# Two-layer modulated block: bidirectional state-space mixer, then gated grouped attention

A Trainium2 kernel in Tile, and a series of changes to it. Each change is traced through the code, then its result is given.

The kernel is unrolled in Python: `xstat` and `wstat` issue PE matmuls on weights that SP loads into `raw` tiles, and `split` turns each tile into two F32R parts on ACT and DVE, so that three products stand for one. Between groups of matmuls they call `tick()`, and generators handed to `spawn` issue the work that follows each projection. In the attention phase `k_seq`, `v1_gen`, `q_gen` and `z_gen` prepare keys, values, queries and gates, and `head_gen` computes scores, softmax and the product in `po`. PSUM banks are counted in Python by `live` and `kept_bank` against `MM = 5`. Tile supplies slots and semaphores, and `in_order` chains the instructions of one engine in the order in which the code issues them.

## The inputs

The reference program's inputs, by name, type and shape:

~~~text
x_prompt: float32 [1, 128, 2048]
x_sample: float32 [1, 256, 2048]
state_l0_ssm_fwd: float32 [1, 32, 64, 128]
state_l0_ssm_bwd: float32 [1, 32, 64, 128]
cache_l1_k: float32 [1, 128, 4, 128]
cache_l1_v: float32 [1, 128, 4, 128]
c: float32 [1, 2048]
c_ctx: float32 [2048]
mod_w0: float32 [2048, 6144]
mod_b0: float32 [6144]
norm_pre0: float32 [2048]
norm_post0: float32 [2048]
l0_w_in: float32 [2048, 12352]
l0_v_gain: float32 [2048]
l0_w_s: float32 [16, 128, 128]
l0_b_s: float32 [16, 128]
l0_conv_w: float32 [5, 4096]
l0_conv_b: float32 [4096]
l0_dt_bias: float32 [2, 32]
l0_a_log: float32 [2, 32]
l0_d_skip: float32 [2, 32]
l0_ssm_norm: float32 [2048]
l0_w_out: float32 [4096, 2048]
mod_w1: float32 [2048, 6144]
mod_b1: float32 [6144]
norm_pre1: float32 [2048]
norm_post1: float32 [2048]
l1_w_in: float32 [2048, 5120]
l1_q_norm: float32 [128]
l1_k_norm: float32 [128]
l1_w_out: float32 [2048, 2048]
~~~

## The kernel

This version passes the check below. Parts that the changes do not touch are left out, as marked.

~~~python
from contextlib import ExitStack
import numpy as np
import concourse.bass as bass
import concourse.tile as tile
from concourse import mybir
F32 = mybir.dt.float32
F32R = mybir.dt.float32r
AF = mybir.ActivationFunctionType
ALU = mybir.AluOpType
AX = mybir.AxisListType
PS = bass.MemoryType.PSUM
D = 2048
P = 128
NT = 3
T = NT * P
KC = D // P
EPS = 1e-6
PADW = 2 + P + 2 + 2 * P + 2
UNIT = 1024
RIM = 48
MM = 5
NR = 3
NS = 4
LAT = 0.12
LAT_PE = 0.2
BIG = 2.0 ** 100
TINY = 1.2e-38
SLACK = -2.3
ET = mybir.EngineType
RING = 6
SIDE = {1: (0, 2), 2: (0, 3), 3: (0, 3), 4: (2, 3), 5: (2, 3), 6: (2, 3), 7: (2, 3)}
KEEP = (ET.PE, ET.Activation, ET.DVE, ET.Pool, ET.SP)
class Clock:
    def __init__(self):
        self.at = dict.fromkeys(("PE", "V", "S", "G", "SP", "DMA"), 1.5)
        self.ready, self.used = {}, {}
        self.slots, self.since = {}, {}
    @staticmethod
    def keys(ap):
        lo = ap.offset
        hi = lo + sum((n - 1) * st for st, n in list(ap.ap)[1:])
        return [(ap.name, b) for b in range(lo // 128, hi // 128 + 1)]
    def tile(self, pool, tag, bufs, t):
        now = [x for x in self.slots.get((pool, tag), [])]
        if len(now) == bufs:
            old = min(now, key=lambda x: self.free(x))
            now.remove(old)
            self.since[t.name] = self.free(old)
        self.slots[pool, tag] = now + [t.name]
        return t
    def free(self, name):
        return max([0.0] + [self.used.get((name, b), 0.0) for b in range(64)]
                   + [self.ready.get((name, b), (0.0,))[0] for b in range(64)])
    def when(self, *aps, e=None):
        t = 0.0
        for ap in aps:
            for k in self.keys(ap):
                end, by = self.ready.get(k, (0.0, e))
                t = max(t, end if by == e else end + (LAT_PE if by == "PE" else LAT))
        return t
    def last(self, ap, e=None):
        return max([self.when(ap, e=e)] + [self.used.get(k, 0.0) for k in self.keys(ap)])
    @staticmethod
    def size(ap):
        n = 1
        for _, m in list(ap.ap)[1:]:
            n *= m
        return n
# ... lines 69 to 109 left out
class Slots:
    def __init__(self, pool, name, bufs, clock):
        self.pool, self.name, self.bufs, self.clock = pool, name, bufs, clock
    def tile(self, shape, dtype, name, bufs=None):
        t = self.pool.tile(shape, dtype, name=name, **({} if bufs is None else {"bufs": bufs}))
        return self.clock.tile(self.name, name, bufs or self.bufs, t)
class Timed:
    def __init__(self, engine, name, clock):
        self.engine, self.name, self.clock = engine, name, clock
    def __getattr__(self, op):
        f = getattr(self.engine, op)
        def call(*a, **kw):
            i = f(*a, **kw)
            self.clock.note(self.name, op, a, kw)
            return i
        return call
class Pairs:
    def __init__(self, pool):
        self.pool, self.tiles = pool, {}
    def add(self, j):
        if j // 2 not in self.tiles:
            self.tiles[j // 2] = self.pool.tile([P, 2, T], F32R, name=f"r{j // 2}")
    def __getitem__(self, at):
        return self.tiles[at[1] // 2][(at[0], at[1] % 2) + tuple(at[2:])]
def build(tc, A, O):
    nc = tc.nc
    clock = Clock()
    V, S, G, PE, SP = (Timed(e, n, clock) for e, n in (
        (nc.vector, "V"), (nc.scalar, "S"), (nc.gpsimd, "G"), (nc.tensor, "PE"), (nc.sync, "SP")))
    BF16 = mybir.dt.bfloat16
    with ExitStack() as ctx:
        def pool(name, bufs=1, space=None, st=ctx, **kw):
            if space is not None:
                kw["space"] = space
            return Slots(st.enter_context(tc.tile_pool(name=name, bufs=bufs, **kw)), name, bufs, clock)
        const = pool("const")
        edge = pool("edge", 1, side="right")
        edge.tile([P, 120], F32, name="edge")
# ... lines 148 to 158 left out
        def spawn(g):
            gens.append([g, 0.0])
# ... lines 161 to 174 left out
        def until(cond):
            n = 0
            while not cond():
                if not tick():
                    clock.at["PE"] += 0.2
                n += 1
                assert n < 2000
        def drain():
            until(lambda: not gens)
        def has(*f):
            return all(x in flags for x in f)
        def bank():
            until(lambda: live[0] + kept_bank[0] < MM)
            return any_bank()
        def any_bank():
            live[0] += 1
            return mm.tile([P, 512], F32, name="mm")
        def free():
            live[0] -= 1
        def smt():
            until(lambda: sm_free)
            sm_free.remove(min(sm_free))
            return sm.tile([P, 512], F32, name="sm")
        def take():
            while not sm_free or min(sm_free) > clock.at["PE"] + SLACK:
                yield
            return smt()
        def give(ps):
            sm_free.append(clock.last(ps))
        plan = []
        def planned(kind, arr, idx):
            for i in idx:
                plan.append((kind, arr, i))
        state = {"dma": 0, "pre": 0, "next": 0, "ring": 0, "raws": 0, "ahead": RING}
        held = {}
        late = []
        def split(r, h, l):
            S.activation(h, r, AF.Copy)
            V.tensor_sub(l, r, h.bitcast(F32))
        def loads(i):
            while state["dma"] < len(plan):
# ... lines 216 to 222 left out
                else:
# ... lines 224 to 226 left out
                    r = raws.tile([P, UNIT], F32, name="raw")
# ... lines 228 to 234 left out
        def slots(kind):
            if kind != "w":
                ks = kept[kind]
                n = len(ks) - (2 if kind == "k" else 0)
                if 0 <= n < 6:
                    if n % 3 == 0:
                        name = ("hH", "hL", "aH", "aL")[n // 3 + (2 if kind == "k" else 0)]
                        kept[kind, "buf"] = (ah["pool"] if name == "aH" else acts).tile(
# ... lines 243 to 246 left out
            h = spl.tile([P, UNIT], F32R, name="wh")
            l = spl.tile([P, UNIT], F32R, name="wl")
# ... lines 249 to 271 left out
        def unit(want="w"):
# ... lines 273 to 279 left out
            return held.pop(i)
        def wstat(ps, xh, xl, k0=0):
            for uu in range(k0 // 8, 2):
                _, h, l = unit()
                hv = h.rearrange("p (k c) -> p k c", k=8)
                lv = l.rearrange("p (k c) -> p k c", k=8)
                for kk in range(8):
# ... lines 287 to 290 left out
                    tick()
        def xstat(pss, xh, xl, tiles=(0, 1, 2), k0=0, k1=KC, again=None):
            for k in range(k0, k1):
                if k % 2 == 0 or k == k0:
                    if again:
                        h, l = kept[again][k // 2]
                        advance(state["next"] - 1)
                    else:
                        h, l = unit()[1:]
                    hv = h.rearrange("p (k c) -> p k c", k=2)
                    lv = l.rearrange("p (k c) -> p k c", k=2)
                kk = k % 2
                for t in tiles:
                    ts = slice(t * P, (t + 1) * P)
                    PE.matmul(pss[t], xh[:, k, ts], hv[:, kk], start=k == 0, stop=False)
                    PE.matmul(pss[t], xh[:, k, ts], lv[:, kk], start=False, stop=False)
                    PE.matmul(pss[t], xl[:, k, ts], hv[:, kk], start=False, stop=k == KC - 1)
                    tick()
# ... lines 309 to 311 left out
        def mixed(arr, idx, extra, every):
            for n, i in enumerate(idx):
                plan.append(("w", arr, i))
                for _ in range(int((n + 1) * every) - int(n * every)):
                    if extra:
                        plan.append(("m",) + extra.pop(0))
# ... lines 318 to 320 left out
        def job(what, kind, arr, idx):
            jobs[len(plan)] = what
            planned(kind, arr, [idx])
        def job_half(n=[0]):
            g, i = half[n[0]]
            n[0] += 1
            job(("half", g, i), "w", "win0", base[g] + 2 * i)
# ... lines 328 to 342 left out
        def plan_group(g, b):
            for i in range(4):
                planned("w", "win0", range(b + 2 * i + ((g, i) in half), b + 2 * i + 2))
# ... lines 346 to 368 left out
        cT = const.tile([P, KC, 2], F32, name="cT")
        SP.dma_start(out=cT, in_=A["cond"])
        scol = const.tile([P, KC, 2], F32, name="scol")
        sel = const.tile([P, 2], F32, name="sel")
        vec = const.tile([P, 12, KC], F32, name="vec")
        cm = const.tile([P, 4, P], F32, name="cm")
# ... lines 375 to 379 left out
        nhalf = const.tile([P, 4], F32, name="nhalf")
        G.memset(nhalf, -0.5)
        modA = [const.tile([P, KC, 2], F32, name=f"modA{l}") for l in range(2)]
        modB = [const.tile([P, KC, 2], F32, name=f"modB{l}") for l in range(2)]
        gcol = const.tile([P, 2, KC], F32, name="gcol")
        acc = const.tile([P, 2, 512], F32, name="acc")
        const.tile([P, RIM], F32, name="rim")
# ... lines 387 to 389 left out
        hH = acts.tile([P, KC, T], F32R, name="hH")
        hL = acts.tile([P, KC, T], F32R, name="hL")
        stx = ExitStack()
        px = pool("px", 1, st=stx, side="right")
        x0 = px.tile([P, NT, D], F32, name="x0")
        early = acts.tile([P, 6, UNIT], F32, name="aL")
# ... lines 396 to 401 left out
        def bc(ap, shape):
            return ap.to_broadcast(shape)
        def rstd(src, n, k=1, eps=EPS):
            t = small.tile([P, 4], F32, name="rs_t")
            r = small.tile([P, 4], F32, name="rs_r")
            V.tensor_scalar(t[:, :k], src, 1.0 / n, eps, op0=ALU.mult, op1=ALU.add)
            G.tensor_tensor(r[:, :k], t[:, :k], nhalf[:, :k], op=ALU.pow)
            return r
        def total(s):
            sr = small.tile([P, 1], F32, name="sr")
            V.tensor_reduce(sr, s, AX.X, ALU.add)
            return rstd(sr, D)
        def cols(n):
            return slice(n * 512, (n + 1) * 512)
# ... lines 416 to 418 left out
        def fold_mod(layer, j, n, sh, scl):
            b = modb[layer]
            V.tensor_tensor(modB[layer][:, j:j + n], sh, bc(b[:, 0, j:j + n].unsqueeze(2), [P, n, 2]), op=ALU.add)
            m = modA[layer][:, j:j + n]
            V.tensor_tensor(m, scl, bc(b[:, 1, j:j + n].unsqueeze(2), [P, n, 2]), op=ALU.add)
            V.scalar_tensor_tensor(m, m, 1.0, bc(npre[layer][:, j:j + n].unsqueeze(2), [P, n, 2]),
                                   op0=ALU.add, op1=ALU.mult)
        def mod_done(layer, blk):
# ... lines 427 to 434 left out
            mr = small.tile([P, 256], F32, name="mr", bufs=1)
# ... lines 436 to 451 left out
            if blk == 11:
# ... lines 453 to 455 left out
                g = small.tile([32, P], F32, name="mr", bufs=1)
# ... lines 457 to 479 left out
        convw = pd.tile([P, 32, 6], F32, name="convw")
        st = ExitStack()
        p0 = pool("p0", 1, st=st)
        xT = p0.tile([P, KC, T], F32, name="xT")
        sc = p0.tile([P, KC, 32], F32, name="sc")
        V.memset(sc, 0.0)
        V.tensor_copy(sc[:, :, 0:2], scol)
        def x_in(t):
            x = x0[:, t]
            if t == 1:
                bs = p0.tile([P, 4, 6], F32, name="bs")
                for q in range(4):
                    V.bn_stats(bs[:, q], x[:, cols(q)])
                ba = small.tile([P, 2], F32, name="ba")
# ... lines 494 to 496 left out
            else:
                ss = small.tile([P, 4], F32, name="ss")
                jk = p0.tile([P, 512], BF16, name="junk")
# ... lines 500 to 514 left out
        def mod_cols(b, rb):
# ... lines 516 to 521 left out
            hb = p0.tile([P, 2, T], F32, name="hb", bufs=1)
# ... lines 523 to 528 left out
            split(hb, hH[:, js], hL[:, js])
        def one(o, wh, wl, k, stop):
            PE.matmul(o, wh, hH[:, k], start=k == 0, stop=False)
            PE.matmul(o, wh, hL[:, k], start=False, stop=False)
            PE.matmul(o, wl, hH[:, k], start=False, stop=stop)
        rows = []
        late_pool = []
        def row(j):
            if not rows:
# ... lines 538 to 541 left out
                rows.extend(late_pool[0].tile([P, 2, T], F32, name=f"r{j}") for j in range(KC // 2))
# ... lines 543 to 548 left out
        def pump():
            while state["dma"] < len(plan):
# ... lines 551 to 559 left out
                else:
# ... lines 561 to 563 left out
                    r = raws.tile([P, UNIT], F32, name="raw")
                SP.dma_start(out=r, in_=A[arr][idx])
                held[n] = [r, None, None]
                state["dma"] += 1
        def product(o, wh, wl, k, stop):
            return k, (wh, wl), lambda: one(o, wh, wl, k, stop)
        def close_w():
            open_w[0] -= 1
        def weights(n):
# ... lines 573 to 578 left out
            h = spl.tile([P, UNIT], F32R, name="wh")
            l = spl.tile([P, UNIT], F32R, name="wl")
# ... lines 581 to 593 left out
            else:
# ... lines 595 to 597 left out
                def begin():
                    o.append(smt())
                def later(k):
                    return k, (hv[:, k], lv[:, k]), lambda: one(o[0][:, :T], hv[:, k], lv[:, k], k, k == 7)
                def end():
                    part[what[1:]] = row((12, 8, 6)[what[1] - 1] + what[2])
                    S.activation(part[what[1:]], o[0][:, :T], AF.Copy)
                    give(o[0])
                    close_w()
# ... lines 607 to 621 left out
        def mod_pair(two):
# ... lines 623 to 633 left out
            if u == 6:
                rb[b] = p0.tile([P, 512], F32, name="rb", bufs=1)
                S.activation(rb[b], ps, AF.Copy)
                give(ps)
        state["pre"] = phase
# ... lines 639 to 641 left out
        dth = p0.tile([P, KC, 64], F32R, name="dth")
        dtl = p0.tile([P, KC, 64], F32R, name="dtl")
        first, dt_ps = None, None
        while mod_at or w_at or rb or any(queue.values()):
# ... lines 646 to 651 left out
            elif rb:
                todo.append((clock.when(rb[min(rb)], e="PE"), 0, "rb"))
            if mod_at and mod_at[1] in held and (jobs[mod_at[0]][2] < 6 or not rb):
                todo.append((clock.when(*[held[n][0] for n in mod_at[:2]], e="PE"), 1, "mod"))
            if w_at and w_at[0] in held and open_w[0] < NS - 1 and first:
                todo.append((clock.when(held[w_at[0]][0], e="S") + 0.3, -1, "w"))
            if not w_at and open_w[0] + state["pre"] - phase < NS - 1 and state["pre"] in held:
                todo.append((clock.when(held[state["pre"]][0], e="S") - 0.3, -1, "pre"))
            for rank, kind in ((2, "part"), (3, "half")):
# ... lines 661 to 667 left out
            if what == "x":
                x_transpose(*xts.pop(0))
                if not xts:
                    stx.close()
                    wide = pool("wide", 1, st=stx, side="right").tile([P, 6, UNIT], F32, name="wide")
# ... lines 673 to 675 left out
            elif what == "rb":
# ... lines 677 to 679 left out
                if b == 1:
                    SP.dma_start(out=convw, in_=A["convw"])
            elif what == "mod":
                mod_pair([mod_at.pop(0), mod_at.pop(0)])
            elif what == "w":
                weights(w_at.pop(0))
            elif what == "pre":
                u = held[state["pre"]]
                u[1:] = slots("w")
                split(*u)
                state["raws"] -= 1
                state["pre"] += 1
            else:
                k, _, put = queue[what].pop(0)
                put()
                while queue[what] and queue[what][0][0] is None:
                    queue[what].pop(0)[2]()
                if what == "part" and k == KC - 1 and not queue["part"]:
                    for i in range(4):
                        part[0, i] = row(2 + i)
                        if i % 2:
                            V.tensor_copy(part[0, i], first[i][:, :T])
                        else:
                            S.activation(part[0, i], first[i][:, :T], AF.Copy)
                        free()
        assert len(part) == len(half) + 4 and not held.keys() & set(range(phase))
        state["next"] = phase
        st.close()
# ... lines 708 to 711 left out
        aL = acts.tile([P, KC, T], F32R, name="aL")
        yb = pv0.tile([P, NT, 512], F32, name="v0")
        st = ExitStack()
        pw = pool("pw", 1, st=st)
        cumT = pd.tile([64, T], F32, name="cumT")
        bj = pd.tile([P, NT, 64], F32, name="bj")
        wdt = pd.tile([P, NT, 64], F32, name="wdt")
        ec = pd.tile([P, NT, 64], F32, name="ec")
        tot = pd.tile([P, NT, 64], F32, name="tot")
        dsk2 = pd.tile([P, 2, 32], F32, name="dsk2")
        dsk = pd.tile([P, 32], F32, name="dsk")
        arow = pd.tile([P, 64], F32, name="arow")
        dtb = pd.tile([64, 1], F32, name="dtb")
# ... lines 725 to 727 left out
        xpad = [pw.tile([P, PADW], F32, name=f"xpad{i}") for i in range(2)]
        for xp in xpad:
            G.memset(xp, 0.0)
        CW = PADW - 4
        def dt_gen():
            V.tensor_tensor(dsk, dsk2[:, 0], dsk2[:, 1], op=ALU.add)
            S.activation(arow, arow, AF.Exp)
            w = pw.tile([64, 4, T], F32, name="EE", bufs=2)
            z, e, u, lg = (w[:, i] for i in range(4))
            w = pw.tile([P, 4, NT, 64], F32, name="EE", bufs=2)
            dtt, da, cum, dm = (w[:, i] for i in range(4))
            eq = pw.tile([64, T], F32, name="tmp", bufs=1)
# ... lines 740 to 760 left out
            for t in range(NT):
                PE.transpose(ps[:, t * 64:(t + 1) * 64], z[:, t * P:(t + 1) * P], ident[0:64, 0:64])
            S.activation(dtt, ps[:, :NT * 64].rearrange("p (a b) -> p a b", a=NT), AF.Copy)
            give(ps)
            V.scalar_tensor_tensor(da, dtt, -1.0, bc(arow.unsqueeze(1), [P, NT, 64]), op0=ALU.mult, op1=ALU.mult)
# ... lines 766 to 779 left out
            for t in range(NT):
                PE.transpose(ps[0:64, t * P:(t + 1) * P], cum[:, t], ident)
            S.activation(cumT, ps[0:64, :T], AF.Copy)
            give(ps)
            SP.dma_start(out=cum_d, in_=cumT)
            flags.add("cum")
            S.activation(wdt, wdt, AF.Exp)
# ... lines 787 to 796 left out
        def conv_gen(g, i, ps):
# ... lines 798 to 805 left out
            for o, cs in ((2, slice(0, P)), (4 + P, slice(P, T))):
# ... lines 807 to 811 left out
                else:
                    S.activation(dst, ps[:, cs], AF.Copy)
            if g > 0:
                free()
            c = pw.tile([P, CW], F32, name="cv", bufs=2)
# ... lines 817 to 822 left out
            yield c
            in_row = g % 2 == 1 and (g < 7 or i < 2)
            before = (6, i) if g == 7 and i > 1 else (5, i + 2) if g == 7 else (g - 2, i)
            while before[0] >= 0 and ("cs", *before) not in flags:
                yield
            if in_row:
                o = row((14 if g == 7 else 12) + i)
            elif i < 2:
                if g not in cs01:
                    cs01[g] = pw.tile([P, 2, T], F32, name="cs01", bufs=1)
                o = cs01[g][:, i]
            else:
                o = pw.tile([P, T], F32, name=f"cs{i}", bufs=1)
# ... lines 836 to 844 left out
        def zs_gen(q, pss):
            yield
            while q > 0 and ("zfree", 2 * q - 1) not in flags:
                yield
            zp = pw.tile([P, NT, 512], F32, name="zs", bufs=1)
# ... lines 850 to 857 left out
        def decay_gen():
# ... lines 859 to 862 left out
            def load(n):
                if n < 32:
                    cbs[n] = pw.tile([P, 2, NT, P], F32, name="cb", bufs=4)
                    SP.dma_start(out=cbs[n].rearrange("p d a b -> p d (a b)"), in_=src[n].partition_broadcast(P))
            def mask(n):
                if n < 32:
                    for d in range(2):
                        G.affine_select(cbs[n][:, d], cbs[n][:, d], [[0, NT], [(1, -1)[d], P]], ALU.is_ge, -BIG,
                                        0, (-1, 1)[d])
            def add(n):
                E = Et[n // 4][:, :, n % 4]
                V.tensor_tensor(E, E, cbs.pop(n)[:, 1], op=ALU.add)
                if n % 4 == 3:
                    flags.add(("Eok", n // 4))
# ... lines 877 to 883 left out
            for n in range(32):
                g, h = n // 4, n % 4
                if h == 0:
                    while g > 1 and ("E", g - 2, 2) not in flags:
                        yield
                    Et[g] = pw.tile([P, NT, 4, P], F32, name="EE", bufs=2)
# ... lines 890 to 899 left out
            add(31)
        busy = set()
        def ssd_gen():
            for g in range(8):
# ... lines 904 to 907 left out
                hm = pw.tile([P, 2, 256], F32, name="hm", bufs=1)
                xb = pw.tile([P, NT, T], F32, name="xb", bufs=1)
                yield (cs[0], cs[1], cs[2])
                for t in range(NT):
                    ps = yield from take()
                    for i in range(3):
                        PE.transpose(ps[:, i * P:(i + 1) * P], cs[i][:, t * P:(t + 1) * P], ident)
                    S.activation(xb[:, t], ps[:, :T], AF.Copy, scale=0.5)
                    give(ps)
                h0 = pw.tile([P, 2, 256], F32, name="h0", bufs=1)
                SP.dma_start(out=h0, in_=A["h0"][g])
                flags.update((("cs", g, 0), ("cs", g, 1)))
                while "dt" not in flags:
                    yield
                def xh(t):
                    return xb[:, t, 0:256].rearrange("p (h c) -> p h c", h=4)
                def xwt(t, d):
                    xw = pw.tile([P, 4, 64], F32, name=f"xw{d}", bufs=1)
                    G.tensor_tensor(xw, xh(t), bc(wdt[:, t, (hs, hb)[d]].unsqueeze(2), [P, 4, 64]), op=ALU.mult)
                    return xw.rearrange("p h c -> p (h c)")
                while g > 1 and ("gated", g - 2) not in flags:
                    yield
                M, ys = {}, {}
                def mk_m(t):
# ... lines 932 to 937 left out
                    M[t] = pw.tile([P, 4, P], F32, name="M", bufs=1)
# ... lines 939 to 949 left out
                def off(t):
                    Cf = cs[3][:, t * P:(t + 1) * P]
                    yield hm
                    po = yield from take()
                    PE.matmul(po[:, 0:256], Cf, h0[:, 0] if t == 1 else hm[:, 0], start=True, stop=True)
                    PE.matmul(po[:, 256:512], Cf, hm[:, 1] if t == 1 else h0[:, 1], start=True, stop=True)
                    tmp = pw.tile([P, 2, 256], F32, name="tmp", bufs=1)
                    V.tensor_tensor(tmp.rearrange("p d (h c) -> p d h c", h=4),
                                    po.rearrange("p (d h c) -> p d h c", d=2, h=4),
                                    bc(ec[:, t].rearrange("p (d h) -> p d h", d=2)[:, :, hs].unsqueeze(3),
                                       [P, 2, 4, 64]), op=ALU.mult)
                    give(po)
                    V.tensor_tensor(ys[t], ys[t], tmp[:, 0], op=ALU.add)
                    V.tensor_tensor(ys[t], ys[t], tmp[:, 1], op=ALU.add)
# ... lines 964 to 971 left out
                so = pw.tile([P, 4, P], F32, name="tmp", bufs=1)
                S.activation(so, ps.rearrange("p (a b) -> p a b", a=4), AF.Copy)
                give(ps)
                xw = [xwt(1, 0), xwt(2, 1)]
# ... lines 976 to 980 left out
                for d in range(2):
                    SP.dma_start(out=O[2 + d][g * 256:(g + 1) * 256, :].rearrange("(a p) n -> p a n", p=P),
                                 in_=so[:, 2 * d:2 * d + 2])
                busy.discard("tmp")
# ... lines 985 to 991 left out
                if g == 7:
                    y7 = pw.tile([P, 2, T], F32, name="cs01", bufs=1).rearrange("p a b -> p (a b)")
# ... lines 994 to 1007 left out
        def gate_gen(g, ys):
# ... lines 1009 to 1012 left out
            for t in range(NT):
# ... lines 1014 to 1016 left out
                ss = small.tile([P, 4], F32, name="ss")
                while "tmp" in busy:
                    yield
                jk = pw.tile([P, 256], BF16, name="tmp", bufs=1)
# ... lines 1021 to 1047 left out
        def xbc(g):
            for i in range(4):
                ps = bank()
                wstat(ps[:, :T], hH, hL, 8 if (g, i) in half else 0)
                spawn(conv_gen(g, i, ps))
# ... lines 1053 to 1056 left out
        for q in range(1, 4):
            pss = [bank() for _ in range(NT)]
            xstat(pss, hH, hL, k1=8)
            xbc(2 * q)
            xstat(pss, hH, hL, k0=8)
            spawn(zs_gen(q, pss))
            xbc(2 * q + 1)
        v = []
        vst = []
        def v_gen(n, pss):
            yield
            if n == 0:
                while ("ssd", 6) not in flags:
                    yield
                v.append(pv0.tile([P, NT, 512], F32, name="v0"))
# ... lines 1072 to 1078 left out
            if n == 3:
                for t in range(NT):
                    yield
                    ba = small.tile([P, 2], F32, name="ba")
# ... lines 1083 to 1087 left out
        for n in range(4):
            pss = [bank() for _ in range(NT)]
            xstat(pss, hH, hL)
            if n == 1:
# ... lines 1092 to 1094 left out
                st0 = ExitStack()
                po_ = pool("po", 1, st=st0)
                st1 = ExitStack()
                pv_ = pool("pv", 1, st=st1)
                out0 = [po_.tile([P, D], F32, name=f"out0_{t}") for t in range(NT)]
                vst.append(pv_.tile([P, NT, 4, 6], F32, name="vst"))
                v += [pv_.tile([P, NT, 512], F32, name=f"v{m}") for m in range(1, 4)]
            spawn(v_gen(n, pss))
        def b_gen(n, pss):
            yield
            for t in range(NT):
                S.activation(out0[t][:, cols(n)], pss[t], AF.Copy)
                free()
        for n in range(4):
# ... lines 1109 to 1112 left out
        gL = acts.tile([P, KC, T], F32R, name="aL")
        def mix_load(j):
            ws = pv_.tile([P, P], F32, name="ws", bufs=2)
            SP.dma_start(out=ws, in_=A["ws"][j])
            bsr = pv_.tile([P, P], F32, name="bsr", bufs=2)
            SP.dma_start(out=bsr, in_=A["bs"][j:j + 1, :].partition_broadcast(P))
            return ws, bsr
        def mix_gen(j, ws, bsr, pu, pz):
            yield
            ug = pv_.tile([P, T], F32, name="ug")
            S.activation(ug, pu[:, :T], AF.Gelu_apprx_tanh)
            free()
            th = pv_.tile([P, T], F32, name="th")
# ... lines 1126 to 1132 left out
            sT = pv_.tile([P, NT, P], F32, name="sT")
# ... lines 1134 to 1140 left out
            gH.add(j)
            split(ug, gH[:, j], gL[:, j])
            flags.add(("mix", j))
        nxt = mix_load(0)
# ... lines 1145 to 1153 left out
        def load_gate(pl, layer, n):
            gn = pl.tile([P, 2, 512], F32, name="gn", bufs=2)
            src = gate_d[layer].rearrange("(c n a) b -> n c (a b)", c=2, n=4)[n]
            SP.dma_start(out=gn, in_=src.partition_broadcast(P))
            return gn
        pss = [bank() for _ in range(NT)]
# ... lines 1160 to 1166 left out
        sq = [pb.tile([P, 4], F32, name=f"sq{t}") for t in range(NT)]
        xstat(pss, gH, gL, k0=14)
        def a_out(n, t, ps, fast):
            o = out0[t][:, cols(n)]
            V.tensor_tensor(o, o, ps, op=ALU.add)
            free()
            jk = pb.tile([P, 512], BF16, name="jk", bufs=2)
            S.activation(jk, o, AF.Square, accum_out=sq[t][:, n:n + 1])
            (V if fast else G).tensor_tensor(o, o, gns[n][:, 0 if t == 0 else 1], op=ALU.mult)
        def a_gen(n, pss):
            yield
            gns.append(load_gate(pb, 0, n + 1))
            for t in range(NT):
                a_out(n, t, pss[t], False)
                yield
        spawn(a_gen(0, pss))
# ... lines 1183 to 1187 left out
        s2s = [pb.tile([P, 4], F32, name=f"s2{t}") for t in range(NT)]
        def x_load(t):
            xrs[t] = pb.tile([P, D], F32, name="xr", bufs=2)
            SP.dma_start(out=xrs[t], in_=A["x"][t])
        def x1_gen(t):
            r = total(sq[t])
            yield
            for n in range(4):
                o = out0[t][:, cols(n)]
                V.scalar_tensor_tensor(o, o, r[:, 0:1], xrs[t][:, cols(n)], op0=ALU.mult, op1=ALU.add)
                jk = pb.tile([P, 512], BF16, name="jk", bufs=2)
# ... lines 1199 to 1201 left out
            rr[t] = total(s2s[t])
            SP.dma_start(out=x1_d[t], in_=out0[t])
            flags.add(("x1", t))
        xnT = {}
        def to_x(t, q):
            xn = xnT[t, q] = pb.tile([P, 512], F32, name="xn", bufs=2)
            S.activation(xn, out0[t][:, cols(q)], AF.Copy, scale=rr[t][:, 0:1])
        def to_t(t, q):
            xn = xnT[t, q]
            ps = xnT[t, q] = bank() if q % 2 else smt()
            for i in range(4):
                PE.transpose(ps[:, i * P:(i + 1) * P], xn[:, i * P:(i + 1) * P], ident)
        def to_b(t, q, E):
            c = 0 if t == 0 else 1
            ps = xnT[t, q]
            hb = xnT[t, q] = pb.tile([P, 4, P], F32, name="hb", bufs=2)
# ... lines 1218 to 1228 left out
        def to_h(t, q):
            ts = slice(t * P, (t + 1) * P)
            hb = xnT[t, q]
            js = slice(4 * q, 4 * q + 4)
            S.activation(hH[:, js, ts], hb, AF.Copy)
            G.tensor_sub(hL[:, js, ts], hb, hH[:, js, ts].bitcast(F32))
        x_load(0)
# ... lines 1236 to 1252 left out
        hH = acts.tile([P, KC, T], F32R, name="hH")
        hL = acts.tile([P, KC, T], F32R, name="hL")
# ... lines 1255 to 1299 left out
        def k_norm(pl, t, ps):
            ss = small.tile([P, 4], F32, name="ss")
            jk = pl.tile([P, P], BF16, name="jk", bufs=2 if pl is pb else 1)
            for h in range(4):
                S.activation(jk, ps[:, h * P:(h + 1) * P], AF.Square, accum_out=ss[:, h:h + 1])
            rk[t] = rstd(ss, P, 4)
# ... lines 1306 to 1321 left out
        oH = ah["pool"].tile([P, KC, T], F32R, name="aH")
        oL = acts.tile([P, KC, T], F32R, name="aL")
        st = ExitStack()
        pk = pool("pk", 1, st=st)
        pa = pool("pa", 1, st=st)
        kT = pk.tile([P, 4, 4 * P], F32, name="kT")
        vH = pk.tile([P, 4, 512], F32R, name="vH")
        vL = pk.tile([P, 4, 512], F32R, name="vL")
        SP.dma_start(out=kT[:, :, P:2 * P], in_=A["ckT"])
        cv = pa.tile([P, 512], F32, name="ro", bufs=1)
        SP.dma_start(out=cv, in_=A["cv"])
        qkn = pk.tile([P, 2, P], F32, name="qkn")
        SP.dma_start(out=qkn, in_=A["qkn"].partition_broadcast(P))
        kq = pa.tile([P, 4, T], F32, name="zs", bufs=2)
        def k_out(t, ps):
            V.tensor_tensor(kq[:, :, t * P:(t + 1) * P], ps.rearrange("p (h c) -> p h c", h=4),
                            bc(rk[t].unsqueeze(2), [P, 4, P]), op=ALU.mult)
            free()
        for t in (0, 1):
            k_out(t, pss[t])
        tab = pk.tile([P, 2, 2, 2, P], F32, name="tab")
        def make_tab():
            rot = pa.tile([P, 2, 2, P], F32, name="of", bufs=1)
            SP.dma_start(out=rot, in_=A["rot"])
            for w in (1, 0):
                G.tensor_tensor(tab[:, w, 0], rot[:, 0], bc(qkn[:, w].unsqueeze(1), [P, 2, P]), op=ALU.mult)
                q4 = qkn[:, w].rearrange("p (a b c) -> p a b c", a=2, b=2)
                for b in range(2):
                    G.tensor_tensor(tab[:, w, 1].rearrange("p t (a b c) -> p t a b c", a=2, b=2)[:, :, :, b],
                                    rot[:, 1].rearrange("p t (a b c) -> p t a b c", a=2, b=2)[:, :, :, b],
                                    bc(q4[:, :, 1 - b].unsqueeze(1), [P, 2, 2, 32]), op=ALU.mult)
                yield
        def rope(q, t, which, dst, flag):
            if t == 0:
                G.tensor_tensor(q, q, bc(qkn[:, which].unsqueeze(1), [P, 4, P]), op=ALU.mult)
                if which == 1:
                    SP.dma_start(out=O[4].rearrange("p (h c) -> p h c", h=4), in_=q)
            else:
                ro = pa.tile([P, 4, 2, 2, 32], F32, name="ro", bufs=1)
                s5 = tab[:, which, 1, t - 1].rearrange("p (a b c) -> p a b c", a=2, b=2)
                for b in range(2):
                    V.tensor_tensor(ro[:, :, :, b], q.rearrange("p h (a b c) -> p h a b c", a=2, b=2)[:, :, :, 1 - b],
                                    bc(s5[:, :, b].unsqueeze(1), [P, 4, 2, 32]), op=ALU.mult)
                G.tensor_tensor(q, q, bc(tab[:, which, 0, t - 1].unsqueeze(1), [P, 4, P]), op=ALU.mult)
                yield q
                V.tensor_tensor(q, q, ro.rearrange("p h a b c -> p h (a b c)"), op=ALU.add)
            yield q
            pt = yield from take()
            for h in range(4):
                PE.transpose(pt[:, h * P:(h + 1) * P], q[:, h], ident)
            o = dst()
            S.activation(o, pt.rearrange("p (h c) -> p h c", h=4), AF.Copy)
            give(pt)
            yield o
            flags.add(flag)
        def k_seq(ps):
            yield
            k_norm(pa, 2, ps)
            yield rk[2]
            k_out(2, ps)
            yield cv
            split(cv, vH[:, 1], vL[:, 1])
            yield from make_tab()
            yield tab
            for t in range(NT):
                c = 0 if t == 0 else (t + 1) * P
                yield from rope(kq[:, :, t * P:(t + 1) * P], t, 1, lambda: kT[:, :, c:c + P], ("k", t))
            flags.add("k done")
        spawn(k_seq(ps2))
        def v1_gen(pss):
            yield
            for t in range(NT):
                b = 0 if t == 0 else t + 1
                split(pss[t], vH[:, b], vL[:, b])
                if t == 0:
                    vo = pa.tile([P, 512], F32, name="pT", bufs=1)
                    S.activation(vo, pss[t], AF.Copy)
                    SP.dma_start(out=O[5], in_=vo)
                free()
            flags.add("vv")
        pss = [bank() for _ in range(NT)]
        xstat(pss, hH, hL)
        spawn(v1_gen(pss))
        qT, zst = {}, {}
        scale = 1.0 / float(P) ** 0.5
        def q_gen(g, pss):
            yield
            rq, qs = [], []
            for t in range(NT):
                ss = small.tile([P, 4], F32, name="ss")
                jk = pa.tile([P, P], BF16, name="jk", bufs=1)
# ... lines 1413 to 1415 left out
            for t in range(NT):
                while g > 0 and ("q", g - 1, t) not in flags:
                    yield
                yield rq[t]
                q = pa.tile([P, 4, P], F32, name="qn", bufs=3)
# ... lines 1421 to 1424 left out
            for t in range(NT):
                while g > 0 and ("sc", g - 1, t) not in flags:
                    yield
                def dst():
                    qT[g, t] = pa.tile([P, 4, P], F32, name="qT", bufs=3)
                    return qT[g, t]
                yield from rope(qs[t], t, 0, dst, ("q", g, t))
        def z_gen(g, h, ps):
            yield
            if h == 0:
                while g == 1 and "k done" not in flags:
                    yield
                zst[g] = pa.tile([P, 4, T], F32, name="zs", bufs=2)
            S.activation(zst[g][:, h], ps[:, :T], AF.Tanh, scale=0.5)
            V.scalar_tensor_tensor(zst[g][:, h], zst[g][:, h], 1.0, ps[:, :T], op0=ALU.add, op1=ALU.mult)
            free()
            flags.add(("z", g, h))
        heads, po, done, pTs, over = [0], {}, {}, {}, set()
        def head_gen(g, t, h):
            k0, nk = (0, 1) if t == 0 else (1, 3)
            w = nk * P
            ps = yield from take()
            PE.matmul(ps[:, :w], qT[g, t][:, h], kT[:, g, k0 * P:k0 * P + w], start=True, stop=True)
            if h == 3:
                flags.add(("sc", g, t))
            mx = small.tile([P, 4], F32, name="mx", bufs=6)
            V.reduce_max(mx[:, 0:1], ps[:, :w], AX.X)
            V.tensor_scalar_mul(mx[:, 0:1], mx[:, 0:1], -scale)
            p = pa.tile([P, T], F32, name="p", bufs=2)
            S.activation(p[:, :w], ps[:, :w], AF.Exp, scale=scale, bias=mx[:, 0:1], accum_out=mx[:, 1:2])
            give(ps)
            yield p
            V.reciprocal(mx[:, 2:3], mx[:, 1:2])
            V.tensor_scalar_mul(p[:, :w], p[:, :w], mx[:, 2:3])
            yield p
            if (g, t) not in pTs:
                while pTs:
                    yield
                tl = pa.tile([P, 2, 3, 4, P], F32R, name="pT", bufs=1)
                pTs[g, t] = tl[:, 0], tl[:, 1]
                done[g, t] = 0
            pH, pL = pTs[g, t]
            pt = yield from take()
            for i in range(nk):
                PE.transpose(pt[:, i * P:(i + 1) * P], p[:, i * P:(i + 1) * P], ident)
            split(pt[:, :w].rearrange("p (a b) -> p a b", a=nk), pH[:, 0:nk, h], pL[:, 0:nk, h])
            give(pt)
            heads[0] -= 1
            done[g, t] += 1
            if done[g, t] == 4:
                yield (pH[:, 0:nk], pL[:, 0:nk])
                while live[0] >= MM:
                    yield
                po[g, t] = any_bank()
                kept_bank[0] = 0
                for i in range(nk):
                    mh, ml = (x[:, i].rearrange("p h c -> p (h c)") for x in (pH, pL))
                    wh, wl = (x[:, k0 + i, g * P:(g + 1) * P] for x in (vH, vL))
                    PE.matmul(po[g, t], wh, mh, start=i == 0, stop=False)
                    PE.matmul(po[g, t], wh, ml, start=False, stop=False)
                    PE.matmul(po[g, t], wl, mh, start=False, stop=i == nk - 1)
                del pTs[g, t]
            if done[g, t] == 4:
                while not has(*[("z", g, i) for i in range(4)]):
                    yield
                ts = slice(t * P, (t + 1) * P)
                of = pa.tile([P, 4, P], F32, name="of", bufs=1)
                V.scalar_tensor_tensor(of, po[g, t].rearrange("p (h c) -> p h c", h=4), 0.5,
                                       zst[g][:, :, ts], op0=ALU.mult, op1=ALU.mult)
                free()
                over.add((g, t))
                kept_bank[0] = int((3, NT - 1) not in po and len(po) == len(over))
                split(of, oH[:, 4 * g:4 * g + 4, ts], oL[:, 4 * g:4 * g + 4, ts])
                flags.add(("attn", g, t))
        def attn_gen():
            while not has("vv", ("k", 0), ("k", 1), ("k", 2)):
                yield
            for g in range(4):
                for t in range(NT):
                    while ("q", g, t) not in flags:
                        yield
                    for h in range(4):
                        while heads[0] >= 2:
                            yield
                        heads[0] += 1
                        spawn(head_gen(g, t, h))
                        yield
        spawn(attn_gen())
        kept_bank[0] = 1
        for g in range(4):
            pss = [bank() for _ in range(NT)]
# ... lines 1516 to 1532 left out
        out1 = [pf.tile([P, D], F32, name=f"out1_{t}") for t in range(NT)]
        sq = [pf.tile([P, 4], F32, name=f"sq{t}") for t in range(NT)]
        def o_out(n, t, ps):
            jk = pf.tile([P, 512], BF16, name="jk", bufs=2)
            S.activation(jk, ps, AF.Square, accum_out=sq[t][:, n:n + 1])
            V.tensor_tensor(out1[t][:, cols(n)], ps, gns[n][:, 0 if t == 0 else 1], op=ALU.mult)
            free()
        def o_gen(n, pss, tiles):
            yield
            if n < 3 and len(gns) == n + 1:
                gns.append(load_gate(pf, 1, n + 1))
            for t in tiles:
                o_out(n, t, pss[t])
        xr = [pf.tile([P, D], F32, name=f"xr{t}") for t in range(NT)]
        def finish(t, n, E=V):
            assert not late
            o = xr[t][:, cols(n)]
            E.scalar_tensor_tensor(o, out1[t][:, cols(n)], rr[t][:, 0:1], o, op0=ALU.mult, op1=ALU.add)
            dst = O[0] if t == 0 else O[1][(t - 1) * P:t * P, :]
            SP.dma_start(out=dst[:, cols(n)], in_=o)
        def finish_gen(t):
            rr[t] = total(sq[t])
            yield
            for n in range(4):
                finish(t, n)
                yield
        xstat(pss, oH, oL, k0=12)
        spawn(o_gen(0, pss, (0, 1, 2)))
        xstat(psb, oH, oL, (0, 1), k0=12)
        spawn(o_gen(1, psb, (0, 1)))
        ps2 = bank()
# ... lines 1564 to 1586 left out
def in_order(tc):
    last = {}
    for i in tc.nc.cur_bb.bb.instructions:
# ... lines 1590 to 1592 left out
        if e in last:
            tc.add_manual_dep(i, last[e], mybir.DependencyInfo(mybir.DependencyClass.NoSync,
                                                               mybir.DependencyReason.DATA), reason="in_order")
        last[e] = i.name
def _wstat(w, first, n):
    k = w.shape[0] // P
    a = w[:, first:first + n * P].reshape(2, k // 2, P, n, P)
    return np.ascontiguousarray(a.transpose(3, 0, 2, 1, 4)).reshape(n * 2, P, UNIT)
def _xstat(w, first, n, width):
    per = UNIT // width
    k = w.shape[0] // P
    a = w[:, first:first + n * width].reshape(k // per, per, P, n, width)
    return np.ascontiguousarray(a.transpose(3, 0, 2, 1, 4)).reshape(n * (k // per), P, UNIT)
def _cols(v):
    return np.ascontiguousarray(v.reshape(KC, P).T)
def _layout(i):
# ... lines 1609 to 1657 left out
    a["ckT"] = np.ascontiguousarray(f["cache_l1_k"][0].transpose(2, 1, 0))
    a["cv"] = f["cache_l1_v"][0].reshape(P, 512)
    a["qkn"] = np.stack([f["l1_q_norm"], f["l1_k_norm"]])
    n, gw = 256, 64
# ... lines 1662 to 1668 left out
_OUTS = [(P, D), (2 * P, D), (D, P), (D, P), (P, 512), (P, 512)]
def kernel(**inputs):
    import concourse.bacc as _bacc
    from concourse.bass_utils import run_bass_kernel_spmd as _run
    nc = _bacc.Bacc("TRN2", target_bir_lowering=False, num_devices=1, dynamic_dma_scratch_size=1024)
    arrays, ins, outs = {}, {}, []
    for name, a in _layout(inputs).items():
        arrays[f"in_{name}_dram"] = a
        ins[name] = nc.dram_tensor(f"in_{name}_dram", a.shape, mybir.dt.from_np(a.dtype), kind="ExternalInput").ap()
    for i, shape in enumerate(_OUTS):
        outs.append(nc.dram_tensor(f"out_{i}_dram", shape, F32, kind="ExternalOutput").ap())
    with tile.TileContext(nc) as tc:
        build(tc, ins, outs)
    r = _run(nc, [arrays], core_ids=[0])
    got = [r.results[0][f"out_{i}_dram"] for i in range(len(_OUTS))]
    return (got[0].reshape(1, P, D), got[1].reshape(1, 2 * P, D), got[2].reshape(1, 32, 64, P),
            got[3].reshape(1, 32, 64, P), got[4].reshape(1, P, 4, P), got[5].reshape(1, P, 4, P))
~~~

## The check

Each version is built for the chip and then run in the instruction-level simulator with its race detector on. The run must end, and the outputs must be finite and agree with the reference within bounds. A version can fail by a data race (a PSUM bank conflict among them), a semaphore race, a deadlock, NaN or inf, wrong values, a read of memory that it has not written, or a refusal by the build. The simulator fills memory that was never written with NaN and refuses most reads of bytes that still belong to an earlier tile. Tile gives a tile its slot at its first write; tiles of one tag take their slots in the order in which the code first writes them, while other ready work may be reordered; a deadlock over slots is found when the kernel is built.

## Change 1, to the kernel above

~~~diff
--- before.py
+++ after.py
@@ -1325,11 +1325,9 @@
         pk = pool("pk", 1, st=st)
         pa = pool("pa", 1, st=st)
         kT = pk.tile([P, 4, 4 * P], F32, name="kT")
-        vH = pk.tile([P, 4, 512], F32R, name="vH")
-        vL = pk.tile([P, 4, 512], F32R, name="vL")
+        vv = pk.tile([P, 4, 512], F32, name="vv")
         SP.dma_start(out=kT[:, :, P:2 * P], in_=A["ckT"])
-        cv = pa.tile([P, 512], F32, name="ro", bufs=1)
-        SP.dma_start(out=cv, in_=A["cv"])
+        SP.dma_start(out=vv[:, 1], in_=A["cv"])
         qkn = pk.tile([P, 2, P], F32, name="qkn")
         SP.dma_start(out=qkn, in_=A["qkn"].partition_broadcast(P))
         kq = pa.tile([P, 4, T], F32, name="zs", bufs=2)
@@ -1379,8 +1377,6 @@
             k_norm(pa, 2, ps)
             yield rk[2]
             k_out(2, ps)
-            yield cv
-            split(cv, vH[:, 1], vL[:, 1])
             yield from make_tab()
             yield tab
             for t in range(NT):
@@ -1391,13 +1387,9 @@
         def v1_gen(pss):
             yield
             for t in range(NT):
-                b = 0 if t == 0 else t + 1
-                split(pss[t], vH[:, b], vL[:, b])
-                if t == 0:
-                    vo = pa.tile([P, 512], F32, name="pT", bufs=1)
-                    S.activation(vo, pss[t], AF.Copy)
-                    SP.dma_start(out=O[5], in_=vo)
+                S.activation(vv[:, 0 if t == 0 else t + 1], pss[t], AF.Copy)
                 free()
+            SP.dma_start(out=O[5], in_=vv[:, 0])
             flags.add("vv")
         pss = [bank() for _ in range(NT)]
         xstat(pss, hH, hL)
@@ -1439,7 +1431,7 @@
             V.scalar_tensor_tensor(zst[g][:, h], zst[g][:, h], 1.0, ps[:, :T], op0=ALU.add, op1=ALU.mult)
             free()
             flags.add(("z", g, h))
-        heads, po, done, pTs, over = [0], {}, {}, {}, set()
+        heads, po, done = [0], {}, {}
         def head_gen(g, t, h):
             k0, nk = (0, 1) if t == 0 else (1, 3)
             w = nk * P
@@ -1457,33 +1449,24 @@
             V.reciprocal(mx[:, 2:3], mx[:, 1:2])
             V.tensor_scalar_mul(p[:, :w], p[:, :w], mx[:, 2:3])
             yield p
-            if (g, t) not in pTs:
-                while pTs:
-                    yield
-                tl = pa.tile([P, 2, 3, 4, P], F32R, name="pT", bufs=1)
-                pTs[g, t] = tl[:, 0], tl[:, 1]
-                done[g, t] = 0
-            pH, pL = pTs[g, t]
             pt = yield from take()
             for i in range(nk):
                 PE.transpose(pt[:, i * P:(i + 1) * P], p[:, i * P:(i + 1) * P], ident)
-            split(pt[:, :w].rearrange("p (a b) -> p a b", a=nk), pH[:, 0:nk, h], pL[:, 0:nk, h])
+            pT = pa.tile([P, 3, P], F32, name="pT", bufs=3)
+            S.activation(pT[:, 0:nk], pt[:, :w].rearrange("p (a b) -> p a b", a=nk), AF.Copy)
             give(pt)
-            heads[0] -= 1
-            done[g, t] += 1
-            if done[g, t] == 4:
-                yield (pH[:, 0:nk], pL[:, 0:nk])
+            yield pT
+            if (g, t) not in po:
                 while live[0] >= MM:
                     yield
                 po[g, t] = any_bank()
                 kept_bank[0] = 0
-                for i in range(nk):
-                    mh, ml = (x[:, i].rearrange("p h c -> p (h c)") for x in (pH, pL))
-                    wh, wl = (x[:, k0 + i, g * P:(g + 1) * P] for x in (vH, vL))
-                    PE.matmul(po[g, t], wh, mh, start=i == 0, stop=False)
-                    PE.matmul(po[g, t], wh, ml, start=False, stop=False)
-                    PE.matmul(po[g, t], wl, mh, start=False, stop=i == nk - 1)
-                del pTs[g, t]
+                done[g, t] = 0
+            for i in range(nk):
+                PE.matmul(po[g, t][:, h * P:(h + 1) * P], vv[:, k0 + i, g * P:(g + 1) * P], pT[:, i],
+                          start=i == 0, stop=i == nk - 1)
+            heads[0] -= 1
+            done[g, t] += 1
             if done[g, t] == 4:
                 while not has(*[("z", g, i) for i in range(4)]):
                     yield
@@ -1492,8 +1475,8 @@
                 V.scalar_tensor_tensor(of, po[g, t].rearrange("p (h c) -> p h c", h=4), 0.5,
                                        zst[g][:, :, ts], op0=ALU.mult, op1=ALU.mult)
                 free()
-                over.add((g, t))
-                kept_bank[0] = int((3, NT - 1) not in po and len(po) == len(over))
+                kept_bank[0] = int((3, NT - 1) not in po and all(x == 4 for x in done.values()))
+                kept_bank[0] = int((3, NT - 1) not in po and len(po) == sum(x == 4 for x in done.values()))
                 split(of, oH[:, 4 * g:4 * g + 4, ts], oL[:, 4 * g:4 * g + 4, ts])
                 flags.add(("attn", g, t))
         def attn_gen():
@@ -1504,7 +1487,7 @@
                     while ("q", g, t) not in flags:
                         yield
                     for h in range(4):
-                        while heads[0] >= 2:
+                        while heads[0] >= 3:
                             yield
                         heads[0] += 1
                         spawn(head_gen(g, t, h))
@@ -1670,7 +1653,7 @@
 def kernel(**inputs):
     import concourse.bacc as _bacc
     from concourse.bass_utils import run_bass_kernel_spmd as _run
-    nc = _bacc.Bacc("TRN2", target_bir_lowering=False, num_devices=1, dynamic_dma_scratch_size=1024)
+    nc = _bacc.Bacc("TRN2", target_bir_lowering=False, num_devices=1, dynamic_dma_scratch_size=4096)
     arrays, ins, outs = {}, {}, []
     for name, a in _layout(inputs).items():
         arrays[f"in_{name}_dram"] = a
~~~

The change drops the vH/vL split, keeps values in one F32 tile vv with per-head products into po, allows three heads in flight, counts kept_bank from done, and raises dynamic_dma_scratch_size to 4096. Two things are to be checked: whether every phase's pools still fit in SBUF beside the larger scratch, and whether three heads in flight can share one po bank and two p slots.

`vH` and `vL`, 8,192 bytes per partition each, become one `vv` of 8,192, and `pT` goes from one slot of 12,288 bytes to three of 1,536. The attention pools shrink by 15,872 while the scratch setting grows by 3,072, and no pool grows. The other phases keep their pools, part of which is left out above; if they have the room, the slot count below decides.

Each head writes its own columns, `po[g, t][:, h * P:(h + 1) * P]`, and issues its matmuls with no yield between them. By the Trainium skill's PSUM page a first matmul clears written-bits, not data, so finished heads keep their sums. The bank can be shared.

`p` has `bufs=2`. It is first written by the Exp and last read by `PE.transpose`, behind two `yield p` and `take()`, and `while heads[0] >= 3` admits a third head meanwhile. Its Exp then waits on ACT for a slot that only an earlier head's transposes release. `in_order` keeps those transposes behind projection matmuls that need `wh` from a later `split`, whose `S.activation` stands behind that Exp. ACT waits for PE and PE for ACT; unsplit `raw` tiles keep their slots too.

Verdict: it deadlocks.

Result: the version deadlocked.

~~~text
DeadlockException: Deadlock detected!
Tile p_12876 (needed by I-12877, InstActivation from kernel.py::122) is waiting for a slot of tag 'p' (without tag= or offset=, a tile's tag is its name) of pool 'pa' (bufs=2); all of that tag's slots are held by p_12856, p_12866.
Tile raw_12899 (needed by I-12900, InstDMACopy from kernel.py::122) is waiting for a slot of tag 'raw' (without tag= or offset=, a tile's tag is its name) of pool 'raws' (bufs=3); all of that tag's slots are held by raw_12803, raw_12840, raw_12846.
If the tiles on a line above must be live at the same time, raise bufs= for their tag or give some of them another tag.
  line 1663, in kernel: with tile.TileContext(nc) as tc:
~~~

## Change 2, to the kernel above

~~~diff
--- before.py
+++ after.py
@@ -1379,8 +1379,6 @@
             k_norm(pa, 2, ps)
             yield rk[2]
             k_out(2, ps)
-            yield cv
-            split(cv, vH[:, 1], vL[:, 1])
             yield from make_tab()
             yield tab
             for t in range(NT):
@@ -1390,11 +1388,12 @@
         spawn(k_seq(ps2))
         def v1_gen(pss):
             yield
+            split(cv, vH[:, 1], vL[:, 1])
             for t in range(NT):
                 b = 0 if t == 0 else t + 1
                 split(pss[t], vH[:, b], vL[:, b])
                 if t == 0:
-                    vo = pa.tile([P, 512], F32, name="pT", bufs=1)
+                    vo = pa.tile([P, 512], F32, name="of", bufs=1)
                     S.activation(vo, pss[t], AF.Copy)
                     SP.dma_start(out=O[5], in_=vo)
                 free()
~~~

The change moves the split of cv from k_seq to v1_gen and gives vo the tag of instead of pT. Two things are to be checked: whether v1_gen's read of cv is issued before rope first writes ro in that single slot, and whether make_tab's last read of rot is issued before vo is first written in the of slot.

With `split(cv, vH[:, 1], vL[:, 1])` in `v1_gen`, `k_seq` has no reason left to wait for `cv` before rope. From its start to the first `ro` write, at t = 1, it has seven fixed yields. `v1_gen` is spawned only after `xstat(pss, hH, hL)` has called `tick()` 48 times. So the `V.tensor_tensor` into `ro` is issued before either read of `cv`, although both tiles use the one slot of `ro`.

DVE then waits for itself. The `ro` write needs the slot that `cv` holds. `cv` releases it after its last reader, the moved split's `V.tensor_sub`. `in_order` chains that subtraction behind the `ro` write, as both are DVE instructions. Neither can start; later weight splits queue behind them, and `raw` tiles are not released.

At the second place no circle exists. Pool's last read of `rot`, for `w = 0` in `make_tab`, precedes rope in `k_seq` and so precedes `vo`, whose `S.activation` would only wait for Pool. The deadlock over `ro` stops the build regardless.

Verdict: it deadlocks.

Result: the version deadlocked.

~~~text
DeadlockException: Deadlock detected!
Tile ro_11567 (needed by I-11568, InstTensorTensor from kernel.py::122) is waiting for a slot of tag 'ro' (without tag= or offset=, a tile's tag is its name) of pool 'pa' (bufs=1); all of that tag's slots are held by ro_11415.
Tile raw_11581 (needed by I-11582, InstDMACopy from kernel.py::122) is waiting for a slot of tag 'raw' (without tag= or offset=, a tile's tag is its name) of pool 'raws' (bufs=3); all of that tag's slots are held by raw_11497, raw_11521, raw_11553.
If the tiles on a line above must be live at the same time, raise bufs= for their tag or give some of them another tag.
  line 1679, in kernel: with tile.TileContext(nc) as tc:
~~~

## Change 3, to the kernel above

~~~diff
--- before.py
+++ after.py
@@ -1394,7 +1394,7 @@
                 b = 0 if t == 0 else t + 1
                 split(pss[t], vH[:, b], vL[:, b])
                 if t == 0:
-                    vo = pa.tile([P, 512], F32, name="pT", bufs=1)
+                    vo = pa.tile([P, 512], F32, name="of", bufs=1)
                     S.activation(vo, pss[t], AF.Copy)
                     SP.dma_start(out=O[5], in_=vo)
                 free()
~~~

The change gives vo in v1_gen the tag of instead of pT, so it shares one slot with rot in make_tab and of in head_gen. Two things are to be checked: whether make_tab's last read of rot is issued before vo is first written, and whether the store of vo to O[5] ends before head_gen first writes of.

`rot`, `vo` and `of` are each 512 F32 per partition, so the `of` slot keeps its 2,048 bytes. `rot` is loaded by SP and read by Pool in `make_tab`. Four yields of `k_seq` precede the last of these reads, at `w = 0`: the bare one, `rk[2]`, `cv`, and the one after `w = 1`. `v1_gen` is spawned only after `xstat(pss, hH, hL)`, with its 48 calls of `tick()`. The reads are thus issued before `S.activation(vo, pss[t], AF.Copy)`, which waits on ACT until Pool has finished; those Pool products read only `rot` and `qkn`, both loaded by DMA. No circle arises.

`SP.dma_start(out=O[5], in_=vo)` lies inside the loop before `flags.add("vv")`, and `attn_gen` spawns no head until `"vv"` is set. Every `of` write on DVE is therefore issued after the store. Tile gives `of` the slot only when the store has completed, and the store needs the copy into `vo` and the SP loads issued before it, none of which waits for that `of` write, so DVE's wait ends. `pT` now serves `head_gen` alone.

Verdict: it passes the check.

Result: the version passed the check.
